# A change to a kernel

A Trainium2 kernel in raw Bass. Each change is traced through the code before it is run; then its result is given, and at the end why.

## The inputs

From the reference program:

~~~python
D_MODEL = 1024
BATCH = 1
SEQ = 256
DEPTH = 2
HEAD_DIM = 64
N_GROUP_HEADS = D_MODEL // (4 * HEAD_DIM)
N_SB_HEADS = N_GROUP_HEADS
N_GLA_HEADS = N_GROUP_HEADS
N_DIL_HEADS = N_GROUP_HEADS
N_FOX_HEADS = N_GROUP_HEADS
N_MIX_HEADS = N_SB_HEADS + N_GLA_HEADS + N_DIL_HEADS + N_FOX_HEADS
GLA_KEY_DIM = HEAD_DIM // 2
GLA_GATE_RANK = 16
GLA_GATE_TAU = 16.0
GLA_CHUNK = 16
DIL_PAIRS = ((128, 1), (512, 4), (2048, 16))
DIL_BLOCK = 128
Q_BLOCK = 128
PEER_HEADS = 8
PEER_N_KEYS = 128
PEER_N_EXPERTS = PEER_N_KEYS * PEER_N_KEYS
PEER_QUERY_DIM = 256
PEER_TOPK = 16
PEER_TOKEN_BLOCK = 128
NORM_EPS = 1e-6
GROUP_W = N_GROUP_HEADS * HEAD_DIM
GLA_QK_W = N_GLA_HEADS * GLA_KEY_DIM
IN_SPLITS = (GROUP_W, GROUP_W, GROUP_W,
             GLA_QK_W, GLA_QK_W, GROUP_W, GROUP_W, GLA_GATE_RANK,
             GROUP_W, GROUP_W, GROUP_W,
             GROUP_W, GROUP_W, GROUP_W, N_FOX_HEADS)
PROJ_W = sum(IN_SPLITS)
_drawn_inputs = setup_inputs
def setup_inputs(seed: int = 0) -> dict:
    key = jax.random.key(seed)
    ks = jax.random.split(key, 14)
    f32 = jnp.float32
    x = jax.random.normal(ks[0], (BATCH, SEQ, D_MODEL), f32)
    norm_mix_g = 1.0 + 0.02 * jax.random.normal(ks[1], (DEPTH, D_MODEL), f32)
    w_in = jax.random.normal(ks[2], (DEPTH, D_MODEL, PROJ_W), f32) * D_MODEL ** -0.5
    w_gla_up = jax.random.normal(ks[3], (DEPTH, GLA_GATE_RANK, GLA_QK_W), f32) * GLA_GATE_RANK ** -0.5
    b_gla = 0.1 * jax.random.normal(ks[4], (DEPTH, GLA_QK_W), f32)
    b_fox = 3.0 + 0.1 * jax.random.normal(ks[5], (DEPTH, N_FOX_HEADS), f32)
    head_norm_g = 1.0 + 0.02 * jax.random.normal(ks[6], (DEPTH, N_MIX_HEADS, HEAD_DIM), f32)
    w_out = jax.random.normal(ks[7], (DEPTH, N_MIX_HEADS * HEAD_DIM, D_MODEL), f32) * (N_MIX_HEADS * HEAD_DIM) ** -0.5
    norm_ffn_g = 1.0 + 0.02 * jax.random.normal(ks[8], (DEPTH, D_MODEL), f32)
    w_peer_q = jax.random.normal(ks[9], (DEPTH, D_MODEL, PEER_HEADS * PEER_QUERY_DIM), f32) * D_MODEL ** -0.5
    peer_sub_keys = jax.random.normal(ks[10], (DEPTH, PEER_HEADS, 2, PEER_N_KEYS, PEER_QUERY_DIM // 2), f32) * (PEER_QUERY_DIM // 2) ** -0.5
    peer_u = jax.random.normal(ks[11], (DEPTH, PEER_N_EXPERTS, D_MODEL), f32) * D_MODEL ** -0.5
    peer_v = 0.25 * jax.random.normal(ks[12], (DEPTH, PEER_N_EXPERTS, D_MODEL), f32)
    norm_final_g = 1.0 + 0.02 * jax.random.normal(ks[13], (D_MODEL,), f32)
    return {'x': x, 'norm_mix_g': norm_mix_g, 'w_in': w_in, 'w_gla_up': w_gla_up, 'b_gla': b_gla,
            'b_fox': b_fox, 'head_norm_g': head_norm_g, 'w_out': w_out, 'norm_ffn_g': norm_ffn_g,
            'w_peer_q': w_peer_q, 'peer_sub_keys': peer_sub_keys, 'peer_u': peer_u, 'peer_v': peer_v,
            'norm_final_g': norm_final_g}
def setup_inputs(seed=0):
    import zlib
    import numpy as np
    out = dict(_drawn_inputs(seed))
    spreads = {}
    factors = {'b_gla': 3.005, 'norm_ffn_g': 2.881, 'norm_final_g': 2.754}
    for name, (base, spread) in spreads.items():
        noise = np.random.default_rng([zlib.crc32(name.encode()), seed]).standard_normal(out[name].shape)
        drawn = base * np.exp(spread * noise) if base else spread * noise
        out[name] = jnp.asarray(drawn.astype(out[name].dtype))
    for name, factor in factors.items():
        out[name] = (out[name] * factor).astype(out[name].dtype)
    return out
~~~

## The kernel

This version passes the check below. Parts that the changes do not touch are left out, as marked.

~~~python
from contextlib import ExitStack
import numpy as np
import concourse.bass as bass
from concourse import mybir
ALU = mybir.AluOpType
ACT = mybir.ActivationFunctionType
AX = mybir.AxisListType
F32 = mybir.dt.float32
BF16 = mybir.dt.bfloat16
F32R = mybir.dt.float32r
U32 = mybir.dt.uint32
P = 128
T = 256
NTB = T // P
D = 1024
KT = D // P
DEPTH = 2
EPS = 1e-6
HD = 64
HV = HD + 1
NH = 16
GH = 4
DK = 32
CH = 32
NCH = T // CH
TAU = 16.0
RANK = 16
FOX0 = 32
SMALL = FOX0 + GH
HEADS = 8
TOPK = 16
NK = 128
HK = HEADS * TOPK
NEG = -1e30
LOWEST = -3.0e38
SLOTS = 4
CF = 1024
C_IN, C_OUT, C_PQ = 24, 8, 16
IN_T = 14
EARLY = 36
LATE = NK - EARLY
M_OUT, M_PQ, M_EARLY = C_IN, C_IN + C_OUT, C_IN + C_OUT + C_PQ
M_DENSE = M_EARLY + EARLY
# ... lines 44 to 51 stand in the diff
for _name, _n in (("subk", 2 * HEADS * NK), ("small", KT * SMALL), ("up", P), ("b_gla", 1), ("b_fox", 1),
                  ("g_mix", KT), ("g_head", KT), ("g_ffn", KT)):
    SIDE[_name] = (_at, _at + _n)
# ... lines 55 to 58 left out
for _name, _n in (("tri", P), ("ones", T), ("k_lt_q", P), ("k_le_q", P), ("dil_count", 3 * P),
                  ("dil_bias", GH * 3 * P), ("fox_mask", 3 * P), ("head_sel", GH * P)):
    MC[_name] = (_at, _at + _n)
    _at += _n
MC_F = _at
KQ = 3 * P
CHOFF = [sum(CH * (c + 1) for c in range(n)) for n in range(NCH + 1)]
GROUPS = T // 4
def host_constants():
    p = np.arange(P)[:, None]
    f = np.arange(P)[None, :]
    mc = np.zeros((P, MC_F), np.float32)
# ... lines 71 to 82 left out
    bias = np.where(count[:, None] > 0, -slopes[None, :, None, None] * d[:, None], NEG)
# ... lines 84 to 91 left out
def build(nc, x_in, stream, side_in, mixc_in, fixed_in, gfin_in, out):
    with ExitStack() as ctx:
        def sb(name, cols, dt=F32):
            return ctx.enter_context(nc.sbuf_tensor(name, [P, cols], dt))
        def sem(name):
            return ctx.enter_context(nc.semaphore(name))
        X = sb("X", NTB * D)[:].rearrange("p (b d) -> p b d", b=NTB)
        HTH = sb("HTH", KT * T, F32R)[:].rearrange("p (k t) -> p k t", k=KT)
        HTL = sb("HTL", KT * T, F32R)[:].rearrange("p (k t) -> p k t", k=KT)
        REG = sb("REG", NK * T)
        RING = sb("RING", SLOTS * CF)[:].rearrange("p (s c) -> p s c", s=SLOTS)
# ... lines 103 to 112 left out
        TINY = sb("TINY", 260)
        psum = ctx.enter_context(nc.psum_tensor("psum", [P, 8, 512], F32))
        ident = FIX[:, 0:P]
        iota = FIX[:, P:2 * P]
        def side(name):
            s, e = SIDE[name]
            return SIDEB[:, s:e]
        subk = side("subk").rearrange("p (c n) -> p c n", n=NK)
        wsmall = side("small").rearrange("p (k c) -> p k c", k=KT)
# ... lines 122 to 128 left out
        def mc(name):
            s, e = MC[name]
            return mixc[:, s:e]
        XN = REG[:, NK * T - NTB * D:].rearrange("p (b d) -> p b d", b=NTB)
        HT = REG[:, NK * T - 2 * NTB * D:NK * T - NTB * D].rearrange("p (k t) -> p k t", k=KT)
        GFIN = REG[:, 0:D]
        QK = reg(14 * T).rearrange("p (c t) -> p c t", t=T)
        AQ, AK, BQ, BK, CQ, CK, DQ, DKEY = 0, 2, 4, 5, 6, 8, 10, 12
        VN = reg(NTB * NH * HV).rearrange("p (b h v) -> p b h v", b=NTB, h=NH)
        RN = reg(NTB * T).rearrange("p (b c) -> p b c", b=NTB)
        SIG = reg(NTB * T).rearrange("p (b c) -> p b c", b=NTB)
        GDT = reg(T)
        GLY, GLA_A, GLC, GLQ = reg(T), reg(T), reg(T), reg(T)
        FOXY, FOXA, FOXC = reg(T), reg(T), reg(T)
        KDEC = reg(CHOFF[NCH])
        PT = [reg(GH * KQ).rearrange("p (h c) -> p h c", h=GH) for _ in range(4)]
        scores_at = at[0]
        SA, SB_, SC, SD = [reg(GH * KQ).rearrange("p (h c) -> p h c", h=GH) for _ in range(4)]
# ... lines 147 to 167 left out
        G = REG[:, :].rearrange("p (j t) -> p j t", t=T)
# ... lines 169 to 174 left out
        RMID, NRMID = TINY[:, 16:16 + NCH], TINY[:, 24:24 + NCH]
        MAXN = TINY[:, 32:48].rearrange("p (g b h) -> p g b h", g=2, b=NTB)
# ... lines 177 to 180 left out
        card_loaded = [sem(f"card_loaded{n}") for n in range(SLOTS)]
        high_ready = sem("high_ready")
        split_ready = sem("split_ready")
        card_used = sem("card_used")
# ... lines 185 to 201 left out
        gd_ready = sem("gd_ready")
        gl_done = sem("gl_done")
        gly_ready = sem("gly_ready")
        gls_ready = sem("gls_ready")
        glc_ready = sem("glc_ready")
        gle_ready = sem("gle_ready")
        glq_ready = sem("glq_ready")
        foxy_ready = sem("foxy_ready")
        foxs_ready = sem("foxs_ready")
        foxc_ready = sem("foxc_ready")
        foxb_done = sem("foxb_done")
        foxb_read = sem("foxb_read")
        proj_read = sem("proj_read")
        r_exp = sem("r_exp")
        a_scores = sem("a_scores")
        a_soft = sem("a_soft")
        a_sp = sem("a_sp")
        a_tail = sem("a_tail")
        a_logw = sem("a_logw")
        a_exp = sem("a_exp")
        b_zeroed = sem("b_zeroed")
# ... lines 223 to 237 stand in the diff
        o_sq = sem("o_sq")
        hvar_ready = sem("hvar_ready")
        hrstd_rough = sem("hrstd_rough")
# ... lines 241 to 249 left out
        chosen_ready = sem("chosen_ready")
        route_done = sem("route_done")
        route_ready = sem("route_ready")
# ... lines 253 to 259 stand in the diff
        gelu_ready = sem("gelu_ready")
        wt_ready = sem("wt_ready")
        x_new = sem("x_new")
# ... lines 263 to 285 stand in the diff
            sp.wait_ge(stored, 16)
# ... lines 287 to 297 stand in the diff
                        gates = GATE[:, bass.ds(r * 16 + s * 4, 4)].unsqueeze(2).to_broadcast([P, 4, NK])
                        pool.tensor_tensor(OH[s][:, 0], OHB[s % 2][:, 0].rearrange("p n t -> p t n"), gates,
                                           ALU.mult).then_inc(onehot_i, 1)
        @block.scalar
        def _(act):
            def rough_rsqrt(dst, tmp, src):
                act.activation(tmp, src, ACT.Ln)
                act.drain()
                return act.activation(dst, tmp, ACT.Exp, scale=-0.5)
# ... lines 307 to 312 left out
            def softplus_tail(dst, src):
                act.activation(dst, src, ACT.Abs)
                act.drain()
# ... lines 316 to 321 stand in the diff
                    act.wait_ge(card_used, l * CARDS + m - SLOTS + 1 + SLOTS * r)
                act.copy(CH_[:, m % SLOTS, :], RING[:, m % SLOTS, :]).then_inc(high_ready, 1)
            act.dma_start(X, x_in.rearrange("a (b p) d -> p (a b) d", p=P)).then_inc(x_new, 16)
            act.dma_start(FIX[:, :], fixed_in).then_inc(start_loaded, 16)
            act.wait_ge(start_loaded, 16)
            with act.Fori(0, DEPTH) as l:
# ... lines 328 to 330 left out
                norm_stats(l * 2)
                for m in range(3):
                    high(l, m)
# ... lines 334 to 357 stand in the diff
                            else:
                                last = act.copy(RN[:, b, :], src)
# ... lines 360 to 392 stand in the diff
                rough_rsqrt(HR0, HR1, HVAR).then_inc(hrstd_rough, 1)
                act.wait_ge(ot_ready, l * 4 + 4)
                act.copy(HTH, OT).then_inc(o_high, 1)
                for u in range(C_OUT):
                    high(l, M_OUT + u + 3)
                act.wait_ge(card_used, l * CARDS + M_PQ)
                for n in range(4):
                    last = act.copy(X[:, n // 2, (n % 2) * 512:(n % 2 + 1) * 512], psum[:, n, :])
# ... lines 401 to 404 left out
                act.copy(HTH, HT).then_inc(h_high, 1)
                for c in range(C_PQ):
                    high(l, M_PQ + c + 3)
                    act.wait_ge(card_used, l * CARDS + M_PQ + c + 1)
                    act.copy(QRY[:, c, :], psum[:, c % 4, 0:T]).then_inc(pq_read, 1)
# ... lines 410 to 414 left out
                with act.Fori(0, EARLY // 4) as r:
                    for s in range(4):
                        high(l, M_EARLY + 3 + s, r)
                        act.wait_ge(card_used, l * CARDS + M_EARLY + r * 4 + s + 1)
# ... lines 419 to 421 left out
                act.activation(GSH[:, :, :, :], GSH[:, :, :, :], ACT.Exp).then_inc(gate_exp, 1)
                def onehot_j_rows(r, s):
                    act.wait_ge(onehot_equal, l * GROUPS + r * 4 + s + 1)
                    act.copy(OH[s % 4][:, 1], OHB[s % 2][:, 1].rearrange("p n t -> p t n")).then_inc(onehot_j, 1)
# ... lines 426 to 443 left out
                def gelu_late(n, used, a):
                    act.wait_ge(card_used, l * CARDS + used)
                    act.wait_ge(wt_ready, l * NK + EARLY + n - 1)
# ... lines 447 to 455 left out
                act.wait_ge(card_used, l * CARDS + CARDS)
                for n in range(4):
                    act.copy(X[:, n // 2, (n % 2) * 512:(n % 2 + 1) * 512], psum[:, n, :]).then_inc(x_new, 1)
# ... lines 459 to 462 left out
        def _(dve):
# ... lines 464 to 472 left out
            def norm_rstd(n):
                dve.wait_ge(sumsq_done, n + 1)
                dve.tensor_scalar(VAR, SUMSQ, 1.0 / D, EPS, ALU.mult, ALU.add).then_inc(var_ready, 1)
                dve.wait_ge(rstd_rough, n + 1)
                refine_rsqrt(RSTD, RT1, RS0, VAR)
            def low(l, m, r=0):
                dve.wait_ge(high_ready, l * CARDS + m + 1 + SLOTS * r)
                dve.tensor_tensor(CL_[:, m % SLOTS, :], RING[:, m % SLOTS, :], CH_[:, m % SLOTS, :].bitcast(F32),
                                  ALU.subtract).then_inc(split_ready, 1)
            def scaled_transpose(dst, done, n, gain):
                for m in range(4):
                    dve.wait_ge(done, n * 4 + m + 1)
                    half = m % 2
# ... lines 486 to 493 left out
            def norm(n, gain):
                norm_rstd(n)
                for b in range(NTB):
                    dve.tensor_scalar(XN[:, b, :], X[:, b, :], RSTD[:, b:b + 1], None, ALU.mult).then_inc(xn_ready, 1)
                scaled_transpose(HT, xt_done, n, gain)
            def norm_low(n):
                dve.wait_ge(h_high, n + 1)
                dve.tensor_tensor(HTL, HT, HTH.bitcast(F32), ALU.subtract).then_inc(h_low, 1)
            def diagonal(t):
                return t.rearrange("p h (b q) -> p h b q", b=3)[:, :, 0:3:2, :]
            def masked(t, src, name):
                m = mc(name).unsqueeze(1).to_broadcast([P, 2, P]).unsqueeze(1).to_broadcast([P, GH, 2, P])
                return dve.tensor_tensor(diagonal(t), diagonal(src), m, ALU.mult)
            def row_max(src, g):
                dve.tensor_reduce(MAXN[:, g, 0, :], src[:, :, 0:P], AX.X, ALU.max)
                dve.tensor_reduce(MAXN[:, g, 1, :], src[:, :, P:KQ], AX.X, ALU.max)
                dve.drain()
                return dve.tensor_scalar(MAXN[:, g, :, :], MAXN[:, g, :, :], -1.0, None, ALU.mult)
            def take_o(l, g, bank, order):
                dve.wait_ge(pv_done, l * 4 + order)
                for b in range(NTB):
                    last = dve.tensor_copy(OALL[:, b, GH * g:GH * g + GH, :],
                                           psum[:, bank + b, 0:GH * HV].rearrange("p (h v) -> p h v", h=GH))
                last.then_inc(o_ready, 1)
            dve.memset(TINY[:, 256:260], 0.0).then_inc(split_ready, SLOTS)
            dve.wait_ge(start_loaded, 16)
            dve.tensor_copy(IOTA4, iota.unsqueeze(2).to_broadcast([P, NK, 4]))
            with dve.Fori(0, DEPTH) as l:
                dve.wait_ge(x_new, l * 4 + 16)
                dve.memset(PT[1][:, :, :], 0.0)
                dve.memset(VN[:, :, :, HD:HV], 1.0).then_inc(b_zeroed, 1)
# ... lines 525 to 541 stand in the diff
                dve.tensor_tensor_scan(GLC, mc("ones"), GLA_A, 0.0, ALU.mult, ALU.add)
                dve.drain()
                mid = GLC.rearrange("p (c s) -> p c s", s=CH)[:, :, CH // 2 - 1:CH // 2]
                dve.tensor_scalar(NRMID.unsqueeze(2), mid, -1.0 / TAU, None, ALU.mult)
                dve.tensor_tensor(GLQ.rearrange("p (c s) -> p c s", s=CH), GLC.rearrange("p (c s) -> p c s", s=CH),
                                  mid.to_broadcast([P, NCH, CH]), ALU.subtract).then_inc(glc_ready, 1)
                dve.wait_ge(foxs_ready, l + 1)
                rows = slice(FOX0, SMALL)
                dve.scalar_tensor_tensor(FOXA[rows, :], FOXY[rows, :], 0.0, FOXA[rows, :], ALU.max, ALU.add)
# ... lines 551 to 564 stand in the diff
                for c in range(NCH):
# ... lines 566 to 597 stand in the diff
                    cols = slice(CH * m, CH * m + CH)
                    mask = mc("k_le_q")[0:r, cols].unsqueeze(1).to_broadcast([r, 2, CH]).unsqueeze(1)\
# ... lines 600 to 617 stand in the diff
                dve.tensor_scalar(HVAR, HSS, 1.0 / HD, EPS, ALU.mult, ALU.add).then_inc(hvar_ready, 1)
                dve.wait_ge(hrstd_rough, l + 1)
                refine_rsqrt(HRS, HR1, HR0, HVAR)
                onrm = ONRM.rearrange("p b (h v) -> p b h v", h=NH)
                dve.tensor_tensor(onrm, OALL[:, :, :, 0:HD], HRS.rearrange("p (b h) -> p b h", b=NTB).unsqueeze(3)
                                  .to_broadcast([P, NTB, NH, HD]), ALU.mult)
                dve.drain()
                dve.tensor_tensor(ONRM[:, :, T:2 * T], ONRM[:, :, T:2 * T], SIG[:, :, :], ALU.mult).then_inc(onrm_ready, 1)
# ... lines 626 to 637 stand in the diff
                    for c in range(2 * HEADS):
                        dve.max(TOPV[:, c, 0:8], SCO[:, b, c, :])
# ... lines 640 to 694 left out
                dve.tensor_tensor(CHOSEN[:, :, 2, :].rearrange("p b (h k) -> p b h k", h=HEADS), GSH,
                                  GREC.unsqueeze(3).to_broadcast([P, NTB, HEADS, TOPK]), ALU.mult).then_inc(chosen_ready, 1)
                for m in range(2):
                    low(l, M_DENSE + m)
                for b in range(NTB):
                    dve.wait_ge(route_done, l * NTB + b + 1)
                    src = psum[:, 6 + b, 0:3 * P].rearrange("p (a t) -> p a t", a=3)
# ... lines 702 to 712 left out
                def early_weights(r, s):
                    dve.wait_ge(gate_copied, l * GROUPS + r * 4 + s + 1)
                    cols = G[:, 0:EARLY, bass.ds(r * 16 + s * 4, 4)]
                    dve.tensor_tensor(cols, psum[:, 4 + s, :].rearrange("p (t j) -> p j t", t=4)[:, 0:EARLY, :],
                                      cols, ALU.mult).then_inc(gate_read, 1)
# ... lines 718 to 730 left out
                def weigh(col, a, used, gelu):
# ... lines 732 to 736 left out
                    dve.wait_ge(card_used, l * CARDS + used)
                    dve.tensor_scalar(WH[:, a, :].unsqueeze(1), wj, 1.0, None, ALU.mult)
                    dve.drain()
                    dve.tensor_tensor(WL[:, a, :].unsqueeze(1), wj, WH[:, a, :].bitcast(F32).unsqueeze(1),
                                      ALU.subtract).then_inc(wt_ready, 1)
# ... lines 742 to 747 left out
                with dve.Fori(0, STEP_PAIRS) as r:
                    for s in range(2):
                        low(l, M_STEP + 2 + 2 * s, r)
                        low(l, M_STEP + 3 + 2 * s, r)
                        weigh(r * 2 + EARLY + s + 1, (s + 1) % 2, M_STEP + 2 * s + r * 4, r * 2 + s + 2)
                low(l, CARDS - 1)
                weigh(NK - 1, 1, CARDS - 3, LATE)
            norm_rstd(DEPTH * 2)
            dve.wait_ge(gfin_loaded, 16)
            for b in range(NTB):
                last = dve.scalar_tensor_tensor(XN[:, b, :], X[:, b, :], RSTD[:, b:b + 1], GFIN, ALU.mult, ALU.mult)
            last.then_inc(y_ready, 1)
# ... lines 760 to 770 stand in the diff
                pe.matmul(out, wh, xl, start=False, stop=False)
                return pe.matmul(out, wl, xh, start=False, stop=stop)
# ... lines 773 to 780 left out
            def columns_first(l, m, bank, r=0):
                wh, wl = [w.rearrange("p (k c) -> p k c", k=KT) for w in card(l, m, r)]
                for k in range(KT):
                    last = product(psum[:, bank, 0:T], wh[:, k, :], wl[:, k, :], HTH[:, k, :], HTL[:, k, :],
                                   k == 0, k == KT - 1)
                last.then_inc(card_used, 1)
            def pv(g, bank):
                for b in range(NTB):
                    for h in range(GH):
                        o = psum[:, bank + b, h * HV:(h + 1) * HV]
                        if b == 0:
                            last = pe.matmul(o, PT[g][:, h, 0:P], VN[:, 0, GH * g + h, :], start=True, stop=True)
                        else:
                            pe.matmul(o, PT[g][:, h, P:2 * P], VN[:, 0, GH * g + h, :], start=True, stop=False)
                            last = pe.matmul(o, PT[g][:, h, 2 * P:KQ], VN[:, 1, GH * g + h, :], start=False, stop=True)
                last.then_inc(pv_done, 1)
            def qk_scores(q, k, bank):
                for h in range(GH):
                    rows = slice(HD * (h % 2), HD * (h % 2) + HD)
                    qT, kT = QK[rows, q + h // 2, :], QK[rows, k + h // 2, :]
                    pe.matmul(psum[:, bank + h, 0:P], qT[:, 0:P], kT[:, 0:P], start=True, stop=True)
                    last = pe.matmul(psum[:, bank + h, P:KQ], qT[:, P:T], kT[:, 0:T], start=True, stop=True)
                return last
            def flip(src, bank):
                for h in range(GH):
                    for n in range(3):
                        last = pe.transpose(psum[:, bank + h, n * P:(n + 1) * P], src[:, h, n * P:(n + 1) * P], ident)
                return last
            pe.wait_ge(start_loaded, 16)
            with pe.Fori(0, DEPTH) as l:
                pe.wait_ge(side_loaded, l * 16 + 16)
# ... lines 812 to 887 stand in the diff
                        last = pe.transpose(psum[:, m, k * P:(k + 1) * P],
                                            ONRM[:, m // 2, (4 * (m % 2) + k) * P:(4 * (m % 2) + k + 1) * P], ident)
# ... lines 890 to 893 left out
                def rows_first(m, ah, al, stop, r=0):
                    ch, cl = card(l, m, r)
                    for n in range(4):
                        tb, half = slice((n // 2) * P, (n // 2 + 1) * P), slice((n % 2) * 512, (n % 2 + 1) * 512)
# ... lines 898 to 919 left out
                def early_columns(r, first):
                    for s in range(4):
                        if s >= 2 or not first:
                            pe.wait_ge(early_read, l * EARLY + r * 4 + s - 1)
# ... lines 924 to 956 left out
                def step(r, s, stop):
                    columns_first(l, M_STEP + 2 * s, 4 + (s + 1) % 2, r)
                    pe.wait_ge(wt_ready, l * NK + EARLY + r * 2 + s + 1)
# ... lines 960 to 966 left out
def kernel(x, norm_mix_g, w_in, w_gla_up, b_gla, b_fox, head_norm_g, w_out, norm_ffn_g,
# ... lines 968 to 983 left out
    stream = np.empty((DEPTH, CARDS, P, CF), f32)
# ... lines 985 to 990 left out
        stream[l, u_at] = peer_u[l].reshape(P, NK, KT, P).transpose(1, 3, 2, 0).reshape(NK, P, CF)
        stream[l, v_at] = peer_v[l].reshape(P, NK, D).transpose(1, 0, 2)
# ... lines 993 to 1021 left out
~~~

## The check

Each version is built for the chip and then run in the instruction-level simulator with its race detector on. The run must end, and the outputs must be finite and agree with the reference within bounds. A version can fail by a data race, a semaphore race, a deadlock, NaN or inf, wrong values, a read of memory that it has not written, or a refusal by the build. The simulator fills memory that was never written with NaN and refuses most reads of bytes that still belong to an earlier tile.

## Change 1, to the kernel above

~~~diff
--- before.py
+++ after.py
@@ -44,8 +44,10 @@
 M_FIRST = M_DENSE + EARLY
 M_STEP = M_FIRST + 1
 CARDS = M_EARLY + 2 * NK
-SPLITS = CARDS - EARLY
+SPLITS = CARDS - M_DENSE
 assert CARDS % SLOTS == 0 and EARLY % SLOTS == 0 and M_EARLY % SLOTS == 0
+AFTER = {"gla_softplus": 3, "a_scores": 5, "gla_decay": 6, "a_tail": 9, "b_scores": 11, "c_scores": 13,
+         "fox_gates": 14, "d_scores": 15, "c_flip": 17, "d_flip": 19, "ab_out": 20, "c_out": 22, "d_out": 23}
 STEP_PAIRS = (LATE - 2) // 2
 SIDE = {}
 _at = 0
@@ -223,15 +225,20 @@
         b_scores = sem("b_scores")
         b_off = sem("b_off")
         c_scores = sem("c_scores")
+        c_read = sem("c_read")
         c_logits = sem("c_logits")
         c_exp = sem("c_exp")
         c_prob = sem("c_prob")
         c_flip = sem("c_flip")
         d_scores = sem("d_scores")
+        d_read = sem("d_read")
         d_logits = sem("d_logits")
         d_exp = sem("d_exp")
         d_flip = sem("d_flip")
-        pt_ready = sem("pt_ready")
+        a_ready = sem("a_ready")
+        b_ready = sem("b_ready")
+        c_ready = sem("c_ready")
+        d_ready = sem("d_ready")
         pv_done = sem("pv_done")
         o_ready = sem("o_ready")
         o_scaled = sem("o_scaled")
@@ -253,7 +260,7 @@
         onehot_equal = sem("onehot_equal")
         onehot_i = sem("onehot_i")
         onehot_j = sem("onehot_j")
-        early_low = sem("early_low")
+        pool_split = sem("pool_split")
         gate_copied = sem("gate_copied")
         gate_done = sem("gate_done")
         gate_read = sem("gate_read")
@@ -263,23 +270,24 @@
         y_ready = sem("y_ready")
         stored = sem("stored")
         block = ctx.enter_context(nc.Block())
+        def v_bank(p):
+            return 4 + 2 * ((p + 1) % 2)
         @block.sync
         def _(sp):
             def load(l, first, r, slot):
                 sp.dma_start(RING[:, slot, :], stream[l * CARDS + first + r * SLOTS + slot])\
                     .then_inc(card_loaded[slot], 16)
             with sp.Fori(0, DEPTH) as l:
-                with sp.Fori(0, M_EARLY // SLOTS + 1) as r:
+                for slot in range(SLOTS):
+                    sp.wait_ge(split_ready, l * SPLITS + slot + 1)
+                    sp.dma_start(RING[:, slot, :], stream[l * CARDS + slot]).then_inc(card_loaded[slot], 16)
+                with sp.Fori(0, M_DENSE // SLOTS) as r:
                     for slot in range(SLOTS):
-                        sp.wait_ge(split_ready, l * SPLITS + r * SLOTS + slot + 1)
-                        load(l, 0, r, slot)
-                with sp.Fori(0, EARLY // SLOTS) as r:
-                    for slot in range(SLOTS):
-                        sp.wait_ge(early_low, l * EARLY + r * SLOTS + slot + 1)
-                        load(l, M_EARLY + SLOTS, r, slot)
+                        sp.wait_ge(pool_split, l * M_DENSE + r * SLOTS + slot + 1)
+                        load(l, SLOTS, r, slot)
                 with sp.Fori(0, (CARDS - M_DENSE - SLOTS) // SLOTS) as r:
                     for slot in range(SLOTS):
-                        sp.wait_ge(split_ready, l * SPLITS + SLOTS + M_EARLY + r * SLOTS + slot + 1)
+                        sp.wait_ge(split_ready, l * SPLITS + SLOTS + r * SLOTS + slot + 1)
                         load(l, M_DENSE + SLOTS, r, slot)
             sp.wait_ge(y_ready, 1)
             sp.dma_start(out.rearrange("a (b p) d -> p (a b) d", p=P), XN).then_inc(stored, 16)
@@ -287,11 +295,11 @@
         @block.gpsimd
         def _(pool):
             with pool.Fori(0, DEPTH) as l:
-                with pool.Fori(0, EARLY // SLOTS) as r:
+                with pool.Fori(0, M_DENSE // SLOTS) as r:
                     for s in range(SLOTS):
-                        pool.wait_ge(high_ready, l * CARDS + M_EARLY + r * SLOTS + s + 1)
+                        pool.wait_ge(high_ready, l * CARDS + r * SLOTS + s + 1)
                         pool.tensor_tensor(CL_[:, s, :], RING[:, s, :], CH_[:, s, :].bitcast(F32),
-                                           ALU.subtract).then_inc(early_low, 1)
+                                           ALU.subtract).then_inc(pool_split, 1)
                 with pool.Fori(0, GROUPS // 4) as r:
                     for s in range(4):
                         pool.wait_ge(onehot_equal, l * GROUPS + r * 4 + s + 1)
@@ -316,6 +324,12 @@
                 act.activation(dst, dst, ACT.Exp, scale=-1.0)
                 act.drain()
                 return act.activation(dst, dst, ACT.Ln, bias=1.0)
+            def softmax_exp(t, g):
+                for b in range(NTB):
+                    for h in range(GH):
+                        cols = slice(0, P) if b == 0 else slice(P, KQ)
+                        last = act.activation(t[:, h, cols], t[:, h, cols], ACT.Exp, bias=MAXN[:, g, b, h:h + 1])
+                return last
             def high(l, m, r=0):
                 act.wait_ge(card_loaded[m % SLOTS], l * (16 * CARDS // SLOTS) + 16 * (m // SLOTS) + 16 * r + 16)
                 if m >= SLOTS:
@@ -334,24 +348,51 @@
                 act.wait_ge(ht_ready, l * 8 + 4)
                 act.copy(HTH, HT).then_inc(h_high, 1)
                 act.wait_ge(small_done, l + 1)
-                act.copy(GDT[0:RANK, :], psum[0:RANK, 7, 0:T]).then_inc(gd_ready, 1)
+                act.copy(GDT[0:RANK, :], psum[0:RANK, 0, 0:T]).then_inc(gd_ready, 1)
                 for c in range(C_IN):
                     high(l, c + 3)
-                    if c == 4:
+                    if c == AFTER["gla_softplus"] + 1:
                         act.wait_ge(gly_ready, l + 1)
                         softplus_tail(GLA_A, GLY).then_inc(gls_ready, 1)
                         act.wait_ge(foxy_ready, l + 1)
                         softplus_tail(FOXA[FOX0:SMALL, :], FOXY[FOX0:SMALL, :]).then_inc(foxs_ready, 1)
+                    if c == AFTER["a_scores"] + 1:
+                        act.wait_ge(a_scores, l + 1)
+                        softplus_tail(SA[:, :, :], psum[:, 0:GH, 0:KQ]).then_inc(a_soft, 1)
+                    if c == AFTER["gla_decay"] + 1:
+                        act.wait_ge(glc_ready, l + 1)
+                        for n in range(NCH):
+                            act.activation(KDEC[:, CHOFF[n]:CHOFF[n + 1]], GLC[:, 0:CH * (n + 1)], ACT.Exp,
+                                           bias=NRMID[:, n:n + 1], scale=1.0 / TAU)
+                        act.activation(GLQ, GLQ, ACT.Exp, scale=-1.0 / TAU).then_inc(gle_ready, 1)
+                    if c == AFTER["a_tail"] + 2:
+                        act.wait_ge(a_logw, l + 1)
+                        act.activation(PT[0][:, :, :], SA[:, :, :], ACT.Exp).then_inc(a_exp, 1)
+                    if c == AFTER["b_scores"] + 1:
+                        act.wait_ge(b_scores, l + 1)
+                        act.copy(PT[1][:, :, P:2 * P], psum[:, 0:GH, P:2 * P]).then_inc(b_off, 1)
+                    if c == AFTER["c_scores"] + 2:
+                        act.wait_ge(c_logits, l + 1)
+                        softmax_exp(SC, 0).then_inc(c_exp, 1)
+                    if c == AFTER["d_scores"] + 2:
+                        act.wait_ge(d_logits, l + 1)
+                        softmax_exp(SD, 1).then_inc(d_exp, 1)
+                    if c == AFTER["c_flip"] + 1:
+                        act.wait_ge(c_flip, l + 1)
+                        act.copy(PT[2][:, :, :], psum[:, 0:GH, 0:KQ]).then_inc(c_ready, 1)
+                    if c == AFTER["d_flip"] + 1:
+                        act.wait_ge(d_flip, l + 1)
+                        act.copy(PT[3][:, :, :], psum[:, 0:GH, 0:KQ]).then_inc(d_ready, 1)
                     act.wait_ge(card_used, l * CARDS + c + 1)
                     if c < IN_T:
-                        act.activation(QK[:, c, :], psum[:, c % 4, 0:T], ACT.Copy,
+                        act.activation(QK[:, c, :], psum[:, 4 + c % 4, 0:T], ACT.Copy,
                                        scale=0.125 if c in (0, 1, 6, 7, 10, 11) else 1.0).then_inc(proj_read, 1)
                     elif c % 2:
                         if c == IN_T + 1:
                             act.wait_ge(b_zeroed, l + 1)
                         p = (c - IN_T) // 2
                         for b in range(NTB):
-                            src = psum[:, 4 + 2 * (p % 2) + b, 0:T]
+                            src = psum[:, v_bank(p) + b, 0:T]
                             if p < 4:
                                 last = act.copy(VN[:, b, GH * p:GH * p + GH, 0:HD],
                                                 src.rearrange("p (h v) -> p h v", h=GH))
@@ -360,33 +401,6 @@
                         last.then_inc(proj_read, 1)
                 act.drain()
                 act.activation(SIG[:, :, :], RN[:, :, :], ACT.Exp, scale=-1.0).then_inc(r_exp, 1)
-                act.wait_ge(glc_ready, l + 1)
-                for c in range(NCH):
-                    act.activation(KDEC[:, CHOFF[c]:CHOFF[c + 1]], GLC[:, 0:CH * (c + 1)], ACT.Exp,
-                                   bias=NRMID[:, c:c + 1], scale=1.0 / TAU)
-                act.activation(GLQ, GLQ, ACT.Exp, scale=-1.0 / TAU).then_inc(gle_ready, 1)
-                act.wait_ge(a_scores, l + 1)
-                softplus_tail(SA[:, :, :], psum[:, 0:GH, 0:KQ]).then_inc(a_soft, 1)
-                act.wait_ge(c_logits, l + 1)
-                for b in range(NTB):
-                    for h in range(GH):
-                        cols = slice(0, P) if b == 0 else slice(P, KQ)
-                        last = act.activation(SC[:, h, cols], SC[:, h, cols], ACT.Exp, bias=MAXN[:, 0, b, h:h + 1])
-                last.then_inc(c_exp, 1)
-                act.wait_ge(a_logw, l + 1)
-                act.activation(PT[0][:, :, :], SA[:, :, :], ACT.Exp).then_inc(a_exp, 1)
-                act.wait_ge(c_flip, l + 1)
-                act.copy(PT[2][:, :, :], psum[:, GH:2 * GH, 0:KQ]).then_inc(pt_ready, 1)
-                act.wait_ge(b_scores, l + 1)
-                act.copy(PT[1][:, :, P:2 * P], psum[:, 0:GH, P:2 * P]).then_inc(b_off, 1)
-                act.wait_ge(d_logits, l + 1)
-                for b in range(NTB):
-                    for h in range(GH):
-                        cols = slice(0, P) if b == 0 else slice(P, KQ)
-                        last = act.activation(SD[:, h, cols], SD[:, h, cols], ACT.Exp, bias=MAXN[:, 1, b, h:h + 1])
-                last.then_inc(d_exp, 1)
-                act.wait_ge(d_flip, l + 1)
-                act.copy(PT[3][:, :, :], psum[:, GH:2 * GH, 0:KQ]).then_inc(pt_ready, 1)
                 act.wait_ge(o_scaled, l + 1)
                 act.activation(OSQ[:, :, :, :], OALL[:, :, :, 0:HD], ACT.Square).then_inc(o_sq, 1)
                 act.wait_ge(hvar_ready, l + 1)
@@ -525,17 +539,12 @@
                 dve.wait_ge(side_loaded, l * 16 + 16)
                 dve.wait_ge(mixc_loaded, l * 16 + 16)
                 norm(l * 2, side("g_mix"))
-                for m in range(3):
-                    low(l, m)
                 norm_low(l * 2)
-                low(l, 3)
                 dve.wait_ge(small_done, l + 1)
-                dve.tensor_scalar(FOXY[FOX0:SMALL, :], psum[FOX0:SMALL, 7, 0:T],
+                dve.tensor_scalar(FOXY[FOX0:SMALL, :], psum[FOX0:SMALL, 0, 0:T],
                                   side("b_fox")[FOX0:SMALL, :], -1.0, ALU.add, ALU.mult).then_inc(foxy_ready, 1)
                 dve.wait_ge(gl_done, l + 1)
-                dve.tensor_scalar(GLY, psum[:, 6, 0:T], side("b_gla"), -1.0, ALU.add, ALU.mult).then_inc(gly_ready, 1)
-                for m in range(4, 8):
-                    low(l, m)
+                dve.tensor_scalar(GLY, psum[:, 1, 0:T], side("b_gla"), -1.0, ALU.add, ALU.mult).then_inc(gly_ready, 1)
                 dve.wait_ge(gls_ready, l + 1)
                 dve.scalar_tensor_tensor(GLA_A, GLY, 0.0, GLA_A, ALU.max, ALU.add)
                 dve.drain()
@@ -551,14 +560,12 @@
                 dve.drain()
                 dve.tensor_tensor_scan(FOXC[rows, :], mc("ones")[rows, :], FOXA[rows, :], 0.0,
                                        ALU.mult, ALU.add).then_inc(foxc_ready, 1)
-                for m in range(8, C_IN + 3):
-                    low(l, m)
-                dve.wait_ge(r_exp, l + 1)
-                dve.tensor_scalar(SIG[:, :, :], SIG[:, :, :], 1.0, None, ALU.add)
-                dve.drain()
-                dve.reciprocal(SIG[:, :, :], SIG[:, :, :])
-                dve.drain()
-                dve.tensor_tensor(SIG[:, :, :], SIG[:, :, :], RN[:, :, :], ALU.mult)
+                dve.wait_ge(a_soft, l + 1)
+                dve.scalar_tensor_tensor(SA[:, :, :], psum[:, 0:GH, 0:KQ], 0.0, SA[:, :, :], ALU.max, ALU.add)
+                dve.drain()
+                dve.tensor_tensor(SB_[:, :, :], psum[:, 0:GH, 0:KQ], SA[:, :, :], ALU.subtract)
+                dve.drain()
+                masked(SA, SA, "k_lt_q").then_inc(a_sp, 1)
                 dve.wait_ge(gle_ready, l + 1)
                 dve.wait_ge(proj_read, l * (IN_T + 5) + 6)
                 dve.scalar_tensor_tensor(GLQ, GLQ, DK ** -0.5, QK[:, BQ, :], ALU.mult, ALU.mult)
@@ -566,32 +573,8 @@
                     last = dve.tensor_tensor(KDEC[:, CHOFF[c]:CHOFF[c + 1]], KDEC[:, CHOFF[c]:CHOFF[c + 1]],
                                              QK[:, BK, 0:CH * (c + 1)], ALU.mult)
                 last.then_inc(glq_ready, 1)
-                dve.wait_ge(foxb_done, l + 1)
-                for h in range(GH):
-                    fb = psum[:, 4 + h, :]
-                    dve.tensor_tensor(SD[:, h, 0:P], fb[:, 0:P], mc("fox_mask")[:, 0:P], ALU.add)
-                    last = dve.tensor_tensor(SD[:, h, P:KQ], fb[:, 0:T], mc("fox_mask")[:, P:KQ], ALU.add)
-                last.then_inc(foxb_read, 1)
-                dve.wait_ge(c_scores, l + 1)
-                dve.tensor_tensor(SC[:, :, :], psum[:, GH:2 * GH, 0:KQ],
-                                  mc("dil_bias").rearrange("p (h c) -> p h c", h=GH), ALU.add)
-                dve.drain()
-                row_max(SC, 0).then_inc(c_logits, 1)
-                dve.wait_ge(a_soft, l + 1)
-                dve.scalar_tensor_tensor(SA[:, :, :], psum[:, 0:GH, 0:KQ], 0.0, SA[:, :, :], ALU.max, ALU.add)
-                dve.drain()
-                dve.tensor_tensor(SB_[:, :, :], psum[:, 0:GH, 0:KQ], SA[:, :, :], ALU.subtract)
-                dve.drain()
-                masked(SA, SA, "k_lt_q").then_inc(a_sp, 1)
-                dve.wait_ge(c_exp, l + 1)
-                dve.tensor_tensor(SC[:, :, :], SC[:, :, :],
-                                  mc("dil_count").unsqueeze(1).to_broadcast([P, GH, KQ]), ALU.mult).then_inc(c_prob, 1)
                 dve.wait_ge(a_tail, l + 1)
                 dve.tensor_tensor(SA[:, :, :], SB_[:, :, :], psum[:, 0:GH, 0:KQ], ALU.subtract).then_inc(a_logw, 1)
-                dve.wait_ge(a_exp, l + 1)
-                masked(PT[0], PT[0], "k_lt_q").then_inc(pt_ready, 1)
-                take_o(l, 0, 0, 1)
-                take_o(l, 2, 4, 2)
                 dve.wait_ge(b_off, l + 1)
                 for m in range(4):
                     r = CH * (m + 1)
@@ -600,18 +583,41 @@
                         .to_broadcast([r, GH, 2, CH])
                     last = dve.tensor_tensor(diagonal(PT[1])[0:r, :, :, cols],
                                              diagonal(psum[:, 0:GH, 0:KQ])[0:r, :, :, cols], mask, ALU.mult)
-                last.then_inc(pt_ready, 1)
+                last.then_inc(b_ready, 1)
+                dve.wait_ge(a_exp, l + 1)
+                masked(PT[0], PT[0], "k_lt_q").then_inc(a_ready, 1)
+                dve.wait_ge(c_scores, l + 1)
+                dve.tensor_tensor(SC[:, :, :], psum[:, 0:GH, 0:KQ],
+                                  mc("dil_bias").rearrange("p (h c) -> p h c", h=GH), ALU.add).then_inc(c_read, 1)
+                dve.drain()
+                row_max(SC, 0).then_inc(c_logits, 1)
+                dve.wait_ge(foxb_done, l + 1)
+                for h in range(GH):
+                    fb = psum[:, h, :]
+                    dve.tensor_tensor(SD[:, h, 0:P], fb[:, 0:P], mc("fox_mask")[:, 0:P], ALU.add)
+                    last = dve.tensor_tensor(SD[:, h, P:KQ], fb[:, 0:T], mc("fox_mask")[:, P:KQ], ALU.add)
+                last.then_inc(foxb_read, 1)
                 dve.wait_ge(d_scores, l + 1)
-                dve.tensor_tensor(SD[:, :, :], psum[:, GH:2 * GH, 0:KQ], SD[:, :, :], ALU.add)
+                dve.tensor_tensor(SD[:, :, :], psum[:, 0:GH, 0:KQ], SD[:, :, :], ALU.add).then_inc(d_read, 1)
+                dve.wait_ge(c_exp, l + 1)
+                dve.tensor_tensor(SC[:, :, :], SC[:, :, :],
+                                  mc("dil_count").unsqueeze(1).to_broadcast([P, GH, KQ]), ALU.mult).then_inc(c_prob, 1)
                 dve.drain()
                 row_max(SD, 1).then_inc(d_logits, 1)
-                take_o(l, 1, 0, 3)
-                take_o(l, 3, 4, 4)
+                take_o(l, 0, 0, 1)
+                take_o(l, 1, 2, 2)
+                take_o(l, 2, 0, 3)
+                take_o(l, 3, 2, 4)
+                dve.wait_ge(r_exp, l + 1)
+                dve.tensor_scalar(SIG[:, :, :], SIG[:, :, :], 1.0, None, ALU.add)
                 dve.drain()
                 dve.reciprocal(RDEN, OALL[:, :, 2 * GH:, HD])
                 dve.drain()
                 dve.tensor_tensor(OALL[:, :, 2 * GH:, 0:HD], OALL[:, :, 2 * GH:, 0:HD],
                                   RDEN.unsqueeze(3).to_broadcast([P, NTB, 2 * GH, HD]), ALU.mult).then_inc(o_scaled, 1)
+                dve.reciprocal(SIG[:, :, :], SIG[:, :, :])
+                dve.drain()
+                dve.tensor_tensor(SIG[:, :, :], SIG[:, :, :], RN[:, :, :], ALU.mult)
                 dve.wait_ge(o_sq, l + 1)
                 dve.tensor_reduce(HSS.rearrange("p (b h) -> p b h", b=NTB), OSQ[:, :, :, :], AX.X, ALU.add)
                 dve.drain()
@@ -626,12 +632,8 @@
                 scaled_transpose(OT, ot_done, l, side("g_head"))
                 dve.wait_ge(o_high, l + 1)
                 dve.tensor_tensor(HTL, OT, HTH.bitcast(F32), ALU.subtract).then_inc(o_low, 1)
-                for u in range(C_OUT):
-                    low(l, M_OUT + u + 3)
                 norm(l * 2 + 1, side("g_ffn"))
                 norm_low(l * 2 + 1)
-                for m in range(M_PQ + 3, M_EARLY):
-                    low(l, m)
                 for b in range(NTB):
                     dve.wait_ge(score_read, l * 2 * NTB + 2 * b + 2)
                     dve.memset(GREC, 0.0)
@@ -760,11 +762,10 @@
         @block.tensor
         def _(pe):
             def card(l, m, r=0):
-                if M_EARLY <= m < M_DENSE:
-                    pe.wait_ge(early_low, l * EARLY + m - M_EARLY + 1 + SLOTS * r)
+                if m < M_DENSE:
+                    pe.wait_ge(pool_split, l * M_DENSE + m + 1 + SLOTS * r)
                 else:
-                    split = m if m < M_EARLY else m - EARLY
-                    pe.wait_ge(split_ready, SLOTS + l * SPLITS + split + 1 + SLOTS * r)
+                    pe.wait_ge(split_ready, SLOTS + l * SPLITS + m - M_DENSE + 1 + SLOTS * r)
                 return CH_[:, m % SLOTS, :], CL_[:, m % SLOTS, :]
             def product(out, wh, wl, xh, xl, start, stop):
                 pe.matmul(out, wh, xh, start=start, stop=False)
@@ -812,76 +813,93 @@
                 flip_norm(l * 2)
                 pe.wait_ge(ht_ready, l * 8 + 4)
                 for k in range(KT):
-                    last = pe.matmul(psum[0:SMALL, 7, 0:T], wsmall[:, k, :], HT[:, k, :], start=(k == 0), stop=(k == KT - 1))
+                    last = pe.matmul(psum[0:SMALL, 0, 0:T], wsmall[:, k, :], HT[:, k, :], start=(k == 0), stop=(k == KT - 1))
                 last.then_inc(small_done, 1)
                 pe.wait_ge(h_low, l * 2 + 1)
                 for c in range(C_IN):
                     if c == 2:
                         pe.wait_ge(gd_ready, l + 1)
-                        pe.matmul(psum[:, 6, 0:T], side("up")[0:RANK, :], GDT[0:RANK, :], start=True, stop=True).then_inc(gl_done, 1)
+                        pe.matmul(psum[:, 1, 0:T], side("up")[0:RANK, :], GDT[0:RANK, :], start=True, stop=True).then_inc(gl_done, 1)
                     if c < IN_T:
                         if c >= 4:
                             pe.wait_ge(proj_read, l * (IN_T + 5) + c - 3)
-                        columns_first(l, c, c % 4)
+                        columns_first(l, c, 4 + c % 4)
                     else:
                         p, half = (c - IN_T) // 2, (c - IN_T) % 2
-                        if half == 0 and p < 2:
-                            pe.wait_ge(gly_ready, l + 1)
-                        elif half == 0:
-                            pe.wait_ge(proj_read, l * (IN_T + 5) + IN_T + p - 1)
+                        if half == 0:
+                            pe.wait_ge(proj_read, l * (IN_T + 5) + (12, 14, 15, 16, 17)[p])
                         wh, wl = [w.rearrange("p (k c) -> p k c", k=4) for w in card(l, c)]
                         for b in range(NTB):
                             for k in range(4):
                                 kk, tb = 4 * half + k, slice(b * P, (b + 1) * P)
-                                last = product(psum[:, 4 + 2 * (p % 2) + b, 0:T], HTH[:, kk, tb], HTL[:, kk, tb],
+                                last = product(psum[:, v_bank(p) + b, 0:T], HTH[:, kk, tb], HTL[:, kk, tb],
                                                wh[:, k, :], wl[:, k, :], kk == 0, kk == KT - 1)
                         last.then_inc(card_used, 1)
-                pe.wait_ge(foxc_ready, l + 1)
-                pe.wait_ge(proj_read, l * (IN_T + 5) + IN_T + 5)
-                for h in range(GH):
-                    last = pe.matmul(psum[:, 4 + h, 0:T], mc("head_sel")[FOX0:SMALL, h * P:(h + 1) * P],
-                                     FOXC[FOX0:SMALL, :], start=True, stop=True)
-                last.then_inc(foxb_done, 1)
-                for h in range(GH):
-                    rows = slice(HD * (h % 2), HD * (h % 2) + HD)
-                    qT, kT = QK[rows, AQ + h // 2, :], QK[rows, AK + h // 2, :]
-                    pe.matmul(psum[:, h, 0:T], kT[:, 0:P], qT[:, 0:T], start=True, stop=True)
-                    last = pe.matmul(psum[:, h, T:KQ], kT[:, P:T], qT[:, P:T], start=True, stop=True)
-                last.then_inc(a_scores, 1)
-                pe.wait_ge(foxb_read, l + 1)
-                qk_scores(CQ, CK, GH).then_inc(c_scores, 1)
-                pe.wait_ge(a_sp, l + 1)
-                for h in range(GH):
-                    pe.matmul(psum[:, h, 0:T], mc("tri"), SA[:, h, 0:T], start=True, stop=False)
-                    pe.matmul(psum[:, h, P:T], mc("ones")[:, 0:P], SA[:, h, T:KQ], start=False, stop=True)
-                    last = pe.matmul(psum[:, h, T:KQ], mc("tri"), SA[:, h, T:KQ], start=True, stop=True)
-                last.then_inc(a_tail, 1)
-                pe.wait_ge(c_prob, l + 1)
-                flip(SC, GH).then_inc(c_flip, 1)
-                pe.wait_ge(pt_ready, l * 4 + 2)
-                pv(0, 0)
-                pv(2, 4)
-                pe.wait_ge(o_ready, l * 4 + 1)
-                pe.wait_ge(glq_ready, l + 1)
-                for h in range(GH):
-                    rows = slice(DK * h, DK * h + DK)
-                    for c in reversed(range(NCH)):
-                        for kb in range(c // 4 + 1):
-                            m = P if kb < c // 4 else CH * (c % 4 + 1)
-                            col = CH * c if kb == 0 else T + CH * (c - 4)
-                            last = pe.matmul(psum[0:m, h, col:col + CH],
-                                             KDEC[rows, CHOFF[c] + kb * P:CHOFF[c] + kb * P + m],
-                                             GLQ[rows, CH * c:CH * c + CH], start=True, stop=True)
-                last.then_inc(b_scores, 1)
-                pe.wait_ge(o_ready, l * 4 + 2)
-                qk_scores(DQ, DKEY, GH).then_inc(d_scores, 1)
-                pe.wait_ge(pt_ready, l * 4 + 3)
-                pe.wait_ge(b_off, l + 1)
-                pv(1, 0)
-                pe.wait_ge(d_exp, l + 1)
-                flip(SD, GH).then_inc(d_flip, 1)
-                pe.wait_ge(pt_ready, l * 4 + 4)
-                pv(3, 4)
+                    if c == AFTER["a_scores"]:
+                        pe.wait_ge(gly_ready, l + 1)
+                        pe.wait_ge(proj_read, l * (IN_T + 5) + 4)
+                        for h in range(GH):
+                            rows = slice(HD * (h % 2), HD * (h % 2) + HD)
+                            qT, kT = QK[rows, AQ + h // 2, :], QK[rows, AK + h // 2, :]
+                            pe.matmul(psum[:, h, 0:T], kT[:, 0:P], qT[:, 0:T], start=True, stop=True)
+                            last = pe.matmul(psum[:, h, T:KQ], kT[:, P:T], qT[:, P:T], start=True, stop=True)
+                        last.then_inc(a_scores, 1)
+                    if c == AFTER["a_tail"]:
+                        pe.wait_ge(a_sp, l + 1)
+                        for h in range(GH):
+                            pe.matmul(psum[:, h, 0:T], mc("tri"), SA[:, h, 0:T], start=True, stop=False)
+                            pe.matmul(psum[:, h, P:T], mc("ones")[:, 0:P], SA[:, h, T:KQ], start=False, stop=True)
+                            last = pe.matmul(psum[:, h, T:KQ], mc("tri"), SA[:, h, T:KQ], start=True, stop=True)
+                        last.then_inc(a_tail, 1)
+                    if c == AFTER["b_scores"]:
+                        pe.wait_ge(a_logw, l + 1)
+                        pe.wait_ge(glq_ready, l + 1)
+                        for h in range(GH):
+                            rows = slice(DK * h, DK * h + DK)
+                            for n in reversed(range(NCH)):
+                                for kb in range(n // 4 + 1):
+                                    m = P if kb < n // 4 else CH * (n % 4 + 1)
+                                    col = CH * n if kb == 0 else T + CH * (n - 4)
+                                    last = pe.matmul(psum[0:m, h, col:col + CH],
+                                                     KDEC[rows, CHOFF[n] + kb * P:CHOFF[n] + kb * P + m],
+                                                     GLQ[rows, CH * n:CH * n + CH], start=True, stop=True)
+                        last.then_inc(b_scores, 1)
+                    if c == AFTER["c_scores"]:
+                        pe.wait_ge(b_ready, l + 1)
+                        qk_scores(CQ, CK, 0).then_inc(c_scores, 1)
+                    if c == AFTER["fox_gates"]:
+                        pe.wait_ge(foxc_ready, l + 1)
+                        pe.wait_ge(c_read, l + 1)
+                        for h in range(GH):
+                            last = pe.matmul(psum[:, h, 0:T], mc("head_sel")[FOX0:SMALL, h * P:(h + 1) * P],
+                                             FOXC[FOX0:SMALL, :], start=True, stop=True)
+                        last.then_inc(foxb_done, 1)
+                    if c == AFTER["d_scores"]:
+                        pe.wait_ge(foxb_read, l + 1)
+                        pe.wait_ge(proj_read, l * (IN_T + 5) + IN_T)
+                        qk_scores(DQ, DKEY, 0).then_inc(d_scores, 1)
+                    if c == AFTER["c_flip"]:
+                        pe.wait_ge(d_read, l + 1)
+                        pe.wait_ge(c_prob, l + 1)
+                        flip(SC, 0).then_inc(c_flip, 1)
+                    if c == AFTER["d_flip"]:
+                        pe.wait_ge(c_ready, l + 1)
+                        pe.wait_ge(d_exp, l + 1)
+                        flip(SD, 0).then_inc(d_flip, 1)
+                    if c == AFTER["ab_out"]:
+                        pe.wait_ge(d_ready, l + 1)
+                        pe.wait_ge(a_ready, l + 1)
+                        pe.wait_ge(proj_read, l * (IN_T + 5) + IN_T + 2)
+                        pv(0, 0)
+                        pv(1, 2)
+                    if c == AFTER["c_out"]:
+                        pe.wait_ge(o_ready, l * 4 + 1)
+                        pe.wait_ge(proj_read, l * (IN_T + 5) + IN_T + 3)
+                        pv(2, 0)
+                    if c == AFTER["d_out"]:
+                        pe.wait_ge(o_ready, l * 4 + 2)
+                        pe.wait_ge(proj_read, l * (IN_T + 5) + IN_T + 4)
+                        pv(3, 2)
                 pe.wait_ge(onrm_ready, l + 1)
                 for m in range(4):
                     for k in range(4):
~~~

### Trace

1. The hunks, in the diff's order.
   - Constants: M_EARLY = 24+8+16 = 48, M_DENSE = 84, CARDS = 304, so `SPLITS` goes from 268 to 220. A table `AFTER` is added.
   - Semaphores: `c_read`, `d_read` and four `*_ready` replace `pt_ready`; `pool_split` replaces `early_low`.
   - SP: ring loads are regrouped. Pool: the low split now covers cards 0..83.
   - ACT: attention pieces move inside the `C_IN` loop; QK is read from banks 4..7 and V through `v_bank`.
   - DVE: the `low` calls for cards below 84 go, the small projections move to banks 0 and 1, and the attention steps are reordered.
   - PE: the `card` waits change and the attention matmuls are interleaved on banks 0..3.

2. Does the ring keep its counts? At l=0 the first four SP waits are `split_ready` 1..4, and `dve.memset(TINY...).then_inc(split_ready, SLOTS)` gives 4. The next loop has 84/4 = 21 trips: trip 0 slot 0 waits `pool_split` 1 and loads card 4; trip 20 slot 3 waits 84 and loads card 87. The last loop has (304-84-4)/4 = 54 trips: trip 0 waits `split_ready` 5, which is card 84's split, and loads 88; trip 53 slot 3 waits 220 and loads 303. At l=1 the first wait is 221, the 217th split, card 300, slot 0. These agree.

3. Are any `low` calls left that would push `split_ready` off? Those removed cover 0..2, 3, 4..7, 8..26, 27..34 and 35..47: all 48 of the cards the DVE split before M_EARLY. Cards 48..83 were Pool's already. That leaves 220 per layer, equal to `SPLITS`. PE waits `SLOTS + l * SPLITS + m - M_DENSE + 1`: 5 for card 84, matching.

4. Can Pool overwrite `CL_[:, s, :]` while PE reads the older card? Pool waits `high_ready`, and `high` for m >= 4 first waits `card_used` up to card m-4. For m < 4 at l=1, ACT has already passed `act.wait_ge(card_used, l * CARDS + CARDS)`. SP reloads a slot only after Pool's split, which itself follows ACT's copy. The hand-over at card 84 from Pool to DVE goes through `high(84)`, which needs card 80 used. Pool's operands are all SBUF, as they must be, since the Trainium skill's PSUM page bars GpSimd from PSUM.

5. Banks 0 and 1, start of a layer. PE writes bank 0 after `ht_ready` l*8+4, when all four normalised halves have been taken. ACT reads rows 0..15 and DVE rows 32..35, different quadrants, as in the old bank 7. `gl` writes bank 1 at c=2 after `gd_ready`. At c=5 the A scores cover banks 0..3; PE waits `gly_ready`, which DVE posts after both its FOXY read and its GLY read, and `gd_ready` was met at c=2. Closed.

6. Banks 4..7 for projections. c=4 reuses bank 4 and waits `proj_read` 1; c=13 reuses bank 5 and waits 10, so c=9 was read. V: p=0 uses 6,7, last held by c=10 and 11, waits 12; p=1 uses 4,5 (c=12, 13), waits 14; p=2, 3, 4 wait 15, 16, 17 for p=0, 1, 2. All right. Between the halves of p=0, the fox matmuls touch banks 0..3 only, so the open accumulation keeps its bits.

7. Banks 0..3, chain of owners.
   - A scores, read by ACT and then DVE; the tail waits `a_sp`, posted after the drain following the SB_ read.
   - `b_scores` waits `a_logw`, posted by the DVE read of the tail.
   - `qk_scores(CQ, CK, 0)` waits `b_ready`; DVE had waited `b_off`, so ACT's read is done as well.
   - Fox waits `c_read`; D waits `foxb_read`; the C flip waits `d_read`; the D flip waits `c_ready`; `pv` waits `d_ready`.
   - `pv(2, 0)` waits `o_ready` 1 and `pv(3, 2)` waits 2, matching the `take_o` orders 1, 2, 3, 4.

8. Operands. C at c=13 needs chunks 6..9, and that trip waited `proj_read` 10. D needs 10..13 and waits 14. `pv(0)` and `pv(1)` need VN groups 0 and 1, count 16 = IN_T+2; groups 2 and 3 wait 17 and 18. The GLQ and KDEC products wait 6 for chunks 4 and 5. Each is the exact count.

9. Is PT[1] written by ACT before the zeroing, since the `b_zeroed` wait comes only at c=15 and the `b_off` copy is at c=12? DVE memsets it at the top of the layer; then come drains, `a_logw`, PE's `b_scores`, and ACT's wait on `b_scores`. The order holds through that chain. The diagonal blocks that DVE fills are disjoint from ACT's P:2P, and DVE waits `b_off`.

10. Deadlock, by trip. ACT performs `high(c+3)` before its extra work, so PE always has three cards ahead.
   - ACT c=6 waits `a_scores`: PE after card 5 needs only `gly_ready` and `proj_read` 4, done.
   - ACT c=7 waits `glc_ready`, which DVE posts before waiting `a_soft`.
   - ACT c=11 waits `a_logw`: PE's tail at c=9 needs `a_sp`; DVE then passes `gle_ready` and `proj_read` 6, both already met.
   - PE c=13 waits `b_ready`: ACT c=12 needs `high(15)` (card 11 used) and `b_scores`, both earlier.
   - PE c=15 waits `proj_read` 14: ACT c=13 has no extra wait.
   - ACT c=15 waits `c_logits`, posted before DVE waits `foxb_done`; DVE then waits `d_scores`, and only after that `c_exp`.
   - ACT c=17 waits `d_logits`, which needs `c_exp` from c=15.
   - PE c=17 waits `c_prob`; ACT c=18 waits `c_flip`; PE c=19 waits `c_ready` and `d_exp`; ACT c=20 waits `d_flip`, after `high(23)`, which needs card 19.
   - PE c=20 waits `d_ready`. DVE's `take_o` then follows, and `r_exp` comes from ACT after its loop.
   No trip closes a circle.

11. Same-engine reads on DVE. SD is written from fox and read after `d_scores`, which PE posts only after `foxb_read`. `row_max(SD, 1)` follows a drain, OALL is drained before the RDEN reciprocal, and SIG is drained between its +1, its reciprocal and its multiply. The Trainium skill's VectorE page says a pipeline flush alone does not make such a read safe; here explicit drains or semaphores stand.

12. Memory overlap. The arrays share REG; counted from a start of 0, SA..SD span columns 16032 to 22176, below HT at 28672, so the earlier score writes do not meet HT or XN. What lines 147 to 167 lay over `scores_at` is not shown. `take_o` now begins after `d_ready`, when SA, SB_, SC and SD are all spent, which is later than before. The names `n`, `m` and `rows` in the new loops shadow nothing that is read afterwards.

13. No fault was found. The riskiest new access is the round-robin use of banks 0..3 in the projection loop, above all the C scores over the B scores; `pe.wait_ge(b_ready, l + 1)` with DVE's `b_off` wait closes it. The forecast is a pass, with the unseen overlays as the remaining doubt.

Verdict before the run: it passes the check (chance of passing: 83 in 100).

### Result

The version passed the check.

## Why change 1 passed

A near version failed with a data race:

~~~text
RaceCondition: Single-core race (core 0)
READ(REG) without proper synchronization with prior op WRITE(REG) which is Activation instruction #19, but this READ is only synchronized with Activation instructions through #18.
Prior Instruction I-377 : ACT Activation wait:S[card_used]>=R[Activation_tmp_374] out=[dt.float32@REG_set+3968:[[32768, 128], [1, 256]]] in=[dt.float32@psum_set+3072:[[4096, 128], [1, 256]], 0, 1, 0] func=ActivationFunctionType.Copy  update:S[proj_read]++1
[cut]
~~~

From that version to this one:

~~~diff
--- before.py
+++ after.py
@@ -838,4 +838,5 @@
                     if c == AFTER["a_scores"]:
                         pe.wait_ge(gly_ready, l + 1)
+                        pe.wait_ge(proj_read, l * (IN_T + 5) + 4)
                         for h in range(GH):
                             rows = slice(HD * (h % 2), HD * (h % 2) + HD)
~~~

The easiest break was the A score block, now issued after card 5 inside the projection loop. Its matmuls read QK chunks 0 to 3 (`AQ` 0, `AK` 2), which ACT writes from PSUM and counts with `proj_read`. Before the change the block stood after the loop, behind `pe.wait_ge(proj_read, l * (IN_T + 5) + IN_T + 5)`, count 19, so all chunks were in place.

At c = 5 the loop's own wait is `c - 3` = 2, which covers chunks 0 and 1 only. `gly_ready` adds no later chunk: it comes from DVE and reaches back to ACT's `gd_ready`, before the loop. The added `pe.wait_ge(proj_read, l * (IN_T + 5) + 4)` covers chunks 2 and 3.

The near version lacks that one line. Its message names the ACT Copy from `psum_set+3072`; 3072 / 512 is bank 6, which ACT copies into QK at c = 2, 6 and 10; of these only c = 2 writes a chunk that the A block reads, chunk 2. The reader is synchronized through #18, and the unordered write is #19. The reader is cut off in the message; it is likely the first A matmul, whose `kT` at h = 0 is chunk 2.

The deciding rule, that a read must be ordered after the prior write, is the message's; the counts come from the code. The simulator's pass settles nothing about a chip; that is not run.

The trace in hindsight. The forecast was right.

The trace did not close the deciding place as a data dependency. Step 8 checks the QK counts for C, D and GLQ but omits A. Step 10 mentions "proj_read 4, done" only while looking for deadlock. Step 13 named another place as riskiest.

Step 12 rested on left-out lines: its "start of 0" was a guess. The message puts chunk 2 at 3968, so QK starts at 3456 and SA to SD span 19488 to 25632, still below HT at 28672. The result settles its open doubt about overlays for the simulator.

To carry over. When a consumer block moves from after a producer loop into that loop, list every chunk it reads and compare the highest with the semaphore count already waited on at that trip; here 4 were needed and the loop gave 2.
